# Filler matrix products on the tensor engine around the opening modulation products, the layer boundary and the routing step

A Trainium2 kernel in raw Bass, reviewed for correctness before it was run.

## The reference

~~~python
import jax, jax.numpy as jnp
from jax import lax
import numpy as np
D_MODEL = 1024
BATCH = 1
SEQ = 128
DEPTH = 2
DEC_BATCH = 1
DEC_SEQ = 256
PAST_LEN = 128
GRID_W = 64
N_Q_HEADS = 8
N_KV_HEADS = 2
GQA_GROUP = N_Q_HEADS // N_KV_HEADS
HEAD_DIM = 64
AXIS_DIM = HEAD_DIM // 2
ATTN_WIDTH = N_Q_HEADS * HEAD_DIM
KV_WIDTH = N_KV_HEADS * HEAD_DIM
ROPE_THETA = 10000.0
Q_BLOCK = 128
HGRN_HEADS = 4
HGRN_K = 128
HGRN_V = 128
HGRN_WIDTH = HGRN_HEADS * HGRN_K
HGRN_CHUNK = 64
N_EXPERTS = 16
N_GROUPS = 4
EXPERTS_PER_GROUP = N_EXPERTS // N_GROUPS
TOP_K = 2
D_FF = 512
EPS = 1e-6
IN_WIDTHS = (ATTN_WIDTH, KV_WIDTH, KV_WIDTH, HGRN_WIDTH, HGRN_WIDTH, HGRN_WIDTH, HGRN_WIDTH, HGRN_WIDTH, D_MODEL, D_MODEL)
IN_COLS = ATTN_WIDTH + 2 * KV_WIDTH + 5 * HGRN_WIDTH + 2 * D_MODEL
kernel_name = 'hybrid_gqa_hgrn2_moe_diffusion_step'
F32 = jnp.float32
def split_points():
    pts, acc = [], 0
    for w in IN_WIDTHS[:-1]:
        acc += w
        pts.append(acc)
    return pts
def rms_norm(x, w):
    xf = x.astype(F32)
    y = xf * lax.rsqrt(jnp.mean(xf * xf, axis=-1, keepdims=True) + EPS)
    return (y * w.astype(F32)).astype(x.dtype)
def modulation(silu_cond, w_mod_l, b_mod_l):
    m = silu_cond @ w_mod_l + b_mod_l
    return jnp.split(m[:, None, :], 6, axis=-1)
def modulate(x, w, shift, scale):
    return rms_norm(x, w) * (1 + scale) + shift
def axial_rope_tables(n_tokens):
    rows = n_tokens // GRID_W
    row_ids = jnp.repeat(jnp.arange(rows), GRID_W).astype(F32)
    col_ids = jnp.tile(jnp.arange(GRID_W), rows).astype(F32)
    inv_freq = ROPE_THETA ** (-jnp.arange(0, AXIS_DIM, 2, dtype=F32) / AXIS_DIM)
    ang_r = row_ids[:, None] * inv_freq[None, :]
    ang_c = col_ids[:, None] * inv_freq[None, :]
    ang = jnp.concatenate([ang_r, ang_r, ang_c, ang_c], axis=-1)
    return jnp.cos(ang), jnp.sin(ang)
def apply_axial_rope(x, cos, sin):
    quarter = AXIS_DIM // 2
    def rot_half(u):
        return jnp.concatenate([-u[..., quarter:], u[..., :quarter]], axis=-1)
    rotated = jnp.concatenate([rot_half(x[..., :AXIS_DIM]), rot_half(x[..., AXIS_DIM:])], axis=-1)
    return (x.astype(F32) * cos + rotated.astype(F32) * sin).astype(x.dtype)
def block_attention(q, k, v):
    b, hkv, g, t, hd = q.shape
    nb = t // Q_BLOCK
    qb = q.reshape(b, hkv, g, nb, Q_BLOCK, hd).transpose(3, 0, 1, 2, 4, 5)
    kf, vf = k.astype(F32), v.astype(F32)
    scale = hd ** -0.5
    def one_block(qblk):
        s = jnp.einsum('bhgqd,bhkd->bhgqk', qblk.astype(F32), kf) * scale
        p = jax.nn.softmax(s, axis=-1)
        return jnp.einsum('bhgqk,bhkd->bhgqd', p, vf).astype(q.dtype)
    out = lax.map(one_block, qb)
    return out.transpose(1, 2, 3, 0, 4, 5).reshape(b, hkv * g, t, hd)
def hgrn_chunk_scan(q, k, v, log_f, s0):
    b, h, t, _ = q.shape
    dv = v.shape[-1]
    nc = t // HGRN_CHUNK
    def to_chunks(a):
        return a.reshape(b, h, nc, HGRN_CHUNK, a.shape[-1]).transpose(2, 0, 1, 3, 4).astype(F32)
    incl = jnp.tril(jnp.ones((HGRN_CHUNK, HGRN_CHUNK), dtype=bool))[:, :, None]
    def step(state, blk):
        qc, kc, vc, gc = blk
        bcum = jnp.cumsum(gc, axis=2)
        o_inter = jnp.einsum('bhck,bhkv->bhcv', qc * jnp.exp(bcum), state)
        diff = bcum[:, :, :, None, :] - bcum[:, :, None, :, :]
        decay = jnp.exp(jnp.where(incl, diff, -jnp.inf))
        scores = jnp.einsum('bhtk,bhsk,bhtsk->bhts', qc, kc, decay)
        o_intra = jnp.einsum('bhts,bhsv->bhtv', scores, vc)
        b_last = bcum[:, :, -1:, :]
        k_dec = kc * jnp.exp(b_last - bcum)
        new_state = jnp.exp(b_last[:, :, 0, :])[..., None] * state + jnp.einsum('bhsk,bhsv->bhkv', k_dec, vc)
        return new_state, o_inter + o_intra
    s_final, o = lax.scan(step, s0.astype(F32), (to_chunks(q), to_chunks(k), to_chunks(v), to_chunks(log_f)))
    return o.transpose(1, 2, 0, 3, 4).reshape(b, h, t, dv), s_final
def layer_lower_bounds(lb_logits):
    p = jax.nn.softmax(lb_logits.astype(F32), axis=0)
    return jnp.cumsum(p, axis=0) - p[0:1]
def hgrn_branch(h_q, h_ff, h_fb, h_i, h_g, lb_f, lb_b, hnorm_w, s0_f, s0_b):
    b, t, _ = h_q.shape
    def heads(a, d):
        return a.reshape(b, t, HGRN_HEADS, d).transpose(0, 2, 1, 3)
    q = heads(jax.nn.silu(h_q.astype(F32)), HGRN_K) * (HGRN_K ** -0.5)
    v = heads(h_i.astype(F32), HGRN_V)
    def gates(hf, lb):
        f = lb + (1.0 - lb) * jax.nn.sigmoid(hf.astype(F32))
        return heads(1.0 - f, HGRN_K), heads(jnp.log(f), HGRN_K)
    k_f, lf_f = gates(h_ff, lb_f)
    k_b, lf_b = gates(h_fb, lb_b)
    o_f, s_f = hgrn_chunk_scan(q, k_f, v, lf_f, s0_f)
    def flip(a):
        return jnp.flip(a, axis=2)
    o_b, s_b = hgrn_chunk_scan(flip(q), flip(k_b), flip(v), flip(lf_b), s0_b)
    o = o_f + flip(o_b)
    o = rms_norm(o, hnorm_w) * jax.nn.silu(heads(h_g.astype(F32), HGRN_V))
    o = o.transpose(0, 2, 1, 3).reshape(b, t, HGRN_WIDTH).astype(h_q.dtype)
    return o, s_f, s_b
def token_mixer(h, lw, rope, ctx):
    b, t, _ = h.shape
    a_q, a_k, a_v, h_q, h_ff, h_fb, h_i, h_g, g_attn, g_hgrn = jnp.split(h @ lw['w_in'], split_points(), axis=-1)
    q = rms_norm(a_q.reshape(b, t, N_Q_HEADS, HEAD_DIM), lw['q_norm']).transpose(0, 2, 1, 3)
    k = rms_norm(a_k.reshape(b, t, N_KV_HEADS, HEAD_DIM), lw['k_norm']).transpose(0, 2, 1, 3)
    v = a_v.reshape(b, t, N_KV_HEADS, HEAD_DIM).transpose(0, 2, 1, 3)
    if ctx is None:
        keys, vals = k, v
        s0_f = jnp.zeros((b, HGRN_HEADS, HGRN_K, HGRN_V), F32)
        s0_b = jnp.zeros((b, HGRN_HEADS, HGRN_K, HGRN_V), F32)
    else:
        ctx_k, ctx_v, s0_f, s0_b = ctx
        cos, sin = rope
        q = apply_axial_rope(q, cos, sin)
        k = apply_axial_rope(k, cos, sin)
        keys = jnp.concatenate([k, ctx_k.astype(k.dtype)], axis=2)
        vals = jnp.concatenate([v, ctx_v.astype(v.dtype)], axis=2)
    attn = block_attention(q.reshape(b, N_KV_HEADS, GQA_GROUP, t, HEAD_DIM), keys, vals)
    attn = attn.transpose(0, 2, 1, 3).reshape(b, t, ATTN_WIDTH)
    rec, s_f, s_b = hgrn_branch(h_q, h_ff, h_fb, h_i, h_g, lw['lb_f'], lw['lb_b'], lw['hnorm'], s0_f, s0_b)
    merged = (jax.nn.sigmoid(g_attn) * (attn @ lw['w_br_attn'])
              + jax.nn.sigmoid(g_hgrn) * (rec @ lw['w_br_hgrn']))
    return merged @ lw['w_out'], (k, v, s_f, s_b)
def moe_ffn(h, lw):
    b, t, d = h.shape
    xt = h.reshape(b * t, d)
    scores = jax.nn.sigmoid((xt @ lw['w_router']).astype(F32))
    sel = scores + lw['b_router'].astype(F32)
    grp_score = lax.top_k(sel.reshape(-1, N_GROUPS, EXPERTS_PER_GROUP), TOP_K)[0].sum(-1)
    best = jnp.argmax(grp_score, axis=-1)
    in_group = (jnp.arange(N_EXPERTS) // EXPERTS_PER_GROUP)[None, :] == best[:, None]
    _, idx = lax.top_k(jnp.where(in_group, sel, -jnp.inf), TOP_K)
    w = jnp.take_along_axis(scores, idx, axis=-1)
    w = w / jnp.sum(w, axis=-1, keepdims=True)
    gates = jnp.sum(jax.nn.one_hot(idx, N_EXPERTS, dtype=F32) * w[..., None], axis=1)
    act = jax.nn.silu(jnp.einsum('nd,edf->nef', xt, lw['w_gate'])) * jnp.einsum('nd,edf->nef', xt, lw['w_up'])
    y = jnp.einsum('nef,efd->nd', act * gates[..., None].astype(act.dtype), lw['w_down'])
    return y.reshape(b, t, d)
def run_layer(x, silu_cond, lw, rope, ctx):
    sh1, sc1, g1, sh2, sc2, g2 = modulation(silu_cond, lw['w_mod'], lw['b_mod'])
    out, ctx_tensors = token_mixer(modulate(x, lw['norm1'], sh1, sc1), lw, rope, ctx)
    x = x + g1 * out
    x = x + g2 * moe_ffn(modulate(x, lw['norm2'], sh2, sc2), lw)
    return x, ctx_tensors
def setup_inputs(seed: int = 0) -> dict:
    key = jax.random.key(seed)
    ks = jax.random.split(key, 32)
    def nrm(k, shape, scale=1.0):
        return jax.random.normal(k, shape, F32) * scale
    return {
        'x_prompt': nrm(ks[0], (BATCH, SEQ, D_MODEL)),
        'x_sample': nrm(ks[1], (DEC_BATCH, DEC_SEQ, D_MODEL)),
        'cache_k': nrm(ks[2], (DEC_BATCH, DEPTH, N_KV_HEADS, PAST_LEN, HEAD_DIM)),
        'cache_v': nrm(ks[3], (DEC_BATCH, DEPTH, N_KV_HEADS, PAST_LEN, HEAD_DIM)),
        'state_fwd': nrm(ks[4], (DEC_BATCH, DEPTH, HGRN_HEADS, HGRN_K, HGRN_V), 0.5),
        'state_bwd': nrm(ks[5], (DEC_BATCH, DEPTH, HGRN_HEADS, HGRN_K, HGRN_V), 0.5),
        'c': nrm(ks[6], (DEC_BATCH, D_MODEL)),
        'c_ctx': nrm(ks[7], (D_MODEL,)),
        'norm1_w': 1.0 + nrm(ks[8], (DEPTH, D_MODEL), 0.02),
        'norm2_w': 1.0 + nrm(ks[9], (DEPTH, D_MODEL), 0.02),
        'w_mod': nrm(ks[10], (DEPTH, D_MODEL, 6 * D_MODEL), 0.5 * D_MODEL ** -0.5),
        'b_mod': nrm(ks[11], (DEPTH, 6 * D_MODEL), 0.02),
        'w_in': nrm(ks[12], (DEPTH, D_MODEL, IN_COLS), D_MODEL ** -0.5),
        'q_norm_w': 1.0 + nrm(ks[13], (DEPTH, HEAD_DIM), 0.02),
        'k_norm_w': 1.0 + nrm(ks[14], (DEPTH, HEAD_DIM), 0.02),
        'hgrn_lb_fwd': 1.0 + nrm(ks[15], (DEPTH, HGRN_WIDTH), 0.1),
        'hgrn_lb_bwd': 1.0 + nrm(ks[16], (DEPTH, HGRN_WIDTH), 0.1),
        'hgrn_norm_w': 1.0 + nrm(ks[17], (DEPTH, HGRN_V), 0.02),
        'w_br_attn': nrm(ks[18], (DEPTH, ATTN_WIDTH, D_MODEL), ATTN_WIDTH ** -0.5),
        'w_br_hgrn': nrm(ks[19], (DEPTH, HGRN_WIDTH, D_MODEL), HGRN_WIDTH ** -0.5),
        'w_out': nrm(ks[20], (DEPTH, D_MODEL, D_MODEL), D_MODEL ** -0.5),
        'w_router': nrm(ks[21], (D_MODEL, N_EXPERTS), D_MODEL ** -0.5),
        'b_router': nrm(ks[22], (N_EXPERTS,), 0.01),
        'w_exp_gate': nrm(ks[23], (DEPTH, N_EXPERTS, D_MODEL, D_FF), D_MODEL ** -0.5),
        'w_exp_up': nrm(ks[24], (DEPTH, N_EXPERTS, D_MODEL, D_FF), D_MODEL ** -0.5),
        'w_exp_down': nrm(ks[25], (DEPTH, N_EXPERTS, D_FF, D_MODEL), D_FF ** -0.5),
    }
def reference(x_prompt, x_sample, cache_k, cache_v, state_fwd, state_bwd, c, c_ctx,
              norm1_w, norm2_w, w_mod, b_mod, w_in, q_norm_w, k_norm_w, hgrn_lb_fwd, hgrn_lb_bwd,
              hgrn_norm_w, w_br_attn, w_br_hgrn, w_out, w_router, b_router,
              w_exp_gate, w_exp_up, w_exp_down):
    lb_f_all = layer_lower_bounds(hgrn_lb_fwd)
    lb_b_all = layer_lower_bounds(hgrn_lb_bwd)
    def layer_weights(l):
        return {'norm1': norm1_w[l], 'norm2': norm2_w[l], 'w_mod': w_mod[l], 'b_mod': b_mod[l],
                'w_in': w_in[l], 'q_norm': q_norm_w[l], 'k_norm': k_norm_w[l],
                'lb_f': lb_f_all[l], 'lb_b': lb_b_all[l], 'hnorm': hgrn_norm_w[l],
                'w_br_attn': w_br_attn[l], 'w_br_hgrn': w_br_hgrn[l], 'w_out': w_out[l],
                'w_router': w_router, 'b_router': b_router,
                'w_gate': w_exp_gate[l], 'w_up': w_exp_up[l], 'w_down': w_exp_down[l]}
    silu_ctx = jax.nn.silu(c_ctx)[None, :]
    xp = x_prompt
    ks_out, vs_out, sf_out, sb_out = [], [], [], []
    for l in range(DEPTH):
        xp, (kc, vc, sf, sb) = run_layer(xp, silu_ctx, layer_weights(l), None, None)
        ks_out.append(kc)
        vs_out.append(vc)
        sf_out.append(sf)
        sb_out.append(sb)
    new_cache_k = jnp.stack(ks_out, axis=1)
    new_cache_v = jnp.stack(vs_out, axis=1)
    new_state_fwd = jnp.stack(sf_out, axis=1)
    new_state_bwd = jnp.stack(sb_out, axis=1)
    rope = axial_rope_tables(x_sample.shape[1])
    silu_c = jax.nn.silu(c)
    xs = x_sample
    for l in range(DEPTH):
        ctx = (cache_k[:, l], cache_v[:, l], state_fwd[:, l], state_bwd[:, l])
        xs, _ = run_layer(xs, silu_c, layer_weights(l), rope, ctx)
    return (xp, xs, new_cache_k, new_cache_v, new_state_fwd, new_state_bwd)
_drawn_inputs = setup_inputs
def setup_inputs(seed=0):
    import zlib
    import numpy as np
    out = dict(_drawn_inputs(seed))
    spreads = {}
    factors = {'cache_k': 3.142,
     'state_fwd': 8.0,
     'state_bwd': 8.0,
     'norm1_w': 2.798,
     'q_norm_w': 8.0,
     'k_norm_w': 2.86,
     'hgrn_norm_w': 4.239}
    for name, (base, spread) in spreads.items():
        noise = np.random.default_rng([zlib.crc32(name.encode()), seed]).standard_normal(out[name].shape)
        drawn = base * np.exp(spread * noise) if base else spread * noise
        out[name] = __import__('jax').numpy.asarray(drawn.astype(out[name].dtype))
    for name, factor in factors.items():
        out[name] = (out[name] * factor).astype(out[name].dtype)
    return out
~~~

## The kernel before

This version passed the check below.

Parts that the change does not touch are left out, as marked.

~~~python
from contextlib import ExitStack
import numpy as np
import concourse.bass as bass
from concourse import mybir
F32 = mybir.dt.float32
I32 = mybir.dt.int32
U8 = mybir.dt.uint8
ALU = mybir.AluOpType
ACT = mybir.ActivationFunctionType
AX = mybir.AxisListType
P = 128
D = 1024
KC = D // P
NT = 3
TOK = NT * P
DEPTH = 2
NQ, NKV, HD = 8, 2, 64
HH, HK = 4, 128
SEG = HH * NT
NE, NG, EPG = 16, 4, 4
FF = 512
BLK = 64
EPS = 1e-6
GRID_W = 64
ROPE_THETA = 10000.0
MAX_EXTRA = 12
YROWS = (NE + MAX_EXTRA) * BLK
XROWS = YROWS + BLK
FAR = 10000.0
NLOAD = NE - 2
MODS = 12
MOD_FIRST = 4
MOD_BEHIND = {"hq": 4, "fb": 6}
MOD_LEV = 8
COL_MODS = [0, 1, 2, 3, 12, 13, 14, 15]
ROW_MODS = [m for m in range(DEPTH * MODS) if m not in COL_MODS]
# ... lines 37 to 45 left out
MIX_UNITS = [mix_units(L) for L in range(DEPTH)]
MIX_SLOTS = 4
NU = [len(u) for u in MIX_UNITS]
UNIT_NO = [{u: n for n, u in enumerate(units)} for units in MIX_UNITS]
LAST_GROUP = {"q": NT - 1, "kv": NT - 1, "hq": HH - 1, "ff": HH - 1, "fb": HH - 1, "i": NT - 1, "g": NT - 1,
# ... lines 51 to 75 left out
GROUPS = [groups(L) for L in range(DEPTH)]
ALL_GROUPS = [(L, g) for L in range(DEPTH) for g in GROUPS[L]]
GROUP_NO = {lg: n for n, lg in enumerate(ALL_GROUPS)}
# ... lines 79 to 85 left out
UNIT_SLOT = [unit_slots(L)[0] for L in range(DEPTH)]
SLOT_LOADS = [[UNIT_SLOT[L].count(s) for s in range(9)] for L in range(DEPTH)]
EXPERT_LOADS = [8] * 3 + [7] * 3 + [1] * 3
FIRST_EXPERTS = [sorted(range(MIX_SLOTS), key=lambda s: unit_slots(L)[1][s]) + [4, 5] for L in range(DEPTH)]
def held_before(L, n):
    return max(i for i in range(n) if UNIT_SLOT[L][i] == UNIT_SLOT[L][n])
ATT_STEPS = 4 * NT
ATT_AT = {g: k for k, g in enumerate([("hq", 3)] + [("ff", h) for h in range(HH)] + [("fb", h) for h in range(HH)]
                                     + [("i", t) for t in range(NT)] + [("g", 0), ("g", 1)])}
NLEV = 7
LEV_STEPS = NLEV + 1
LEV_TILES = LEV_STEPS * NT
O_BANK = (6, 7, 2)
SMALL_LOADS = 16 * 9
X0 = 16 * (XROWS // P + 1)
VPE, VDVE = 7, 7
V0 = VPE - 1
C_ID, C_TRI, C_ONE, C_IOTA, C_E64, C_OB, C_BEFORE, C_COS, C_SIN, C_SEL = 0, 128, 256, 384, 448, 464, 480, 496, 624, 752
NCONST = 784
def shape_constants():
# ... lines 106 to 120 left out
    sign = np.tile(np.repeat([-1.0, 1.0], 16), 2).astype(np.float32)
# ... lines 122 to 131 left out
def build(nc, a, o):
    y_prompt, y_sample, new_k, new_v, new_sf, new_sb = o
    mod_scr = nc.dram_tensor("mod_scr", [DEPTH, 2, 6 * D], F32, kind="Internal").ap()
    x_scr = nc.dram_tensor("x_scr", [XROWS, D], F32, kind="Internal").ap()
    with ExitStack() as ctx:
        def sb(name, shape, dt=F32):
            return ctx.enter_context(nc.sbuf_tensor(name, shape, dt))
        def sem(name):
            return ctx.enter_context(nc.semaphore(name))
# ... lines 141 to 148 left out
        gen = hT_gen[:, KC * TOK:KC * TOK + 9240]
        const = sb("const", [P, NCONST])
        masks = sb("masks", [P, LEV_STEPS, P], U8)
        prow = sb("prow", [48, P])
# ... lines 153 to 169 left out
        nov = sb("nov", [1, NE], I32)
        ident = const[:, C_ID:C_ID + P]
        tri = const[:, C_TRI:C_TRI + P]
        ones = const[:, C_ONE:C_ONE + P]
        iota = const[:, C_IOTA:C_IOTA + BLK]
        S = ring[:, 4:6, :].rearrange("p a b -> p (a b)")
        Q = S[:, 0:1536].rearrange("p (t c) -> p t c", t=NT)
# ... lines 177 to 182 left out
        PT = S[:, 7168:7936].rearrange("p (u k) -> p u k", u=2)
        AT = S[:, 1536:3072].rearrange("p (s t) -> p s t", s=SEG)
        E = [S[:, 3072:4608], S[:, 4608:6144]]
        orow = E[1].rearrange("p (t c) -> p t c", t=NT)
        MB = modb[:, 0:2].rearrange("p a b c -> p (a b c)")
        attnT = MB[:, 0:1536].rearrange("p (r t) -> p r t", r=4)
        W = [S[:, 6144:7680], MB[:, 1536:3072]]
        LR = (E, W)
# ... lines 191 to 221 left out
        CT = [g(TOK) for _ in range(2)]
# ... lines 223 to 233 left out
        pG = [ctx.enter_context(nc.psum_tensor(f"pG{i}", [P, 512], F32)) for i in range(2)]
        pS = ctx.enter_context(nc.psum_tensor("pS", [P, 2, 512], F32))
        pX = [ctx.enter_context(nc.psum_tensor(f"pX{i}", [P, 512], F32)) for i in range(4)]
# ... lines 237 to 365 left out
        EVAC = {
# ... lines 367 to 389 left out
        def _(sp):
# ... lines 391 to 395 left out
            sp.dma_start(prow[32:48, :], a["norm1_w"].rearrange("l (k c) -> (l k) c", k=KC)).then_inc(setup_in, 16)
            sp.dma_start(const[:, :], a["consts"]).then_inc(setup_in, 16)
            ov = sp.alloc_register("sp_further")
            sp.reg_mov(ov, 0)
# ... lines 400 to 430 left out
            for L in range(DEPTH):
# ... lines 432 to 472 left out
                def behind(p, c0, c):
                    n, e, s0 = p * 2 + c0, p * 2 + c, 3 * ((c + 1) % 2)
                    sp.wait_ge(e_gate, p * 2 + (L * NE + c0 + 1))
                    further_done(n, gate_and_up=True)
                    expert(L, e, s0, 0)
                    sp.wait_ge(e_up, p * 2 + (L * NE + c0 + 1))
# ... lines 479 to 498 left out
        def _(pool):
# ... lines 500 to 517 left out
            for L in range(DEPTH):
# ... lines 519 to 537 left out
                for n in range(2 * NT):
# ... lines 539 to 548 left out
                    if t > 0:
                        link(last)
                        cos = const[:, C_COS + HD * (t - 1):C_COS + HD * t]
                        sin = const[:, C_SIN + HD * (t - 1):C_SIN + HD * t].rearrange("p (a b c) -> p a b c", a=2, b=2)
                        A = scratch[:, 0:HD * heads].rearrange("p (h d) -> p h d", h=heads)
                        B = scratch[:, 512:512 + HD * heads].rearrange("p (h d) -> p h d", h=heads)
# ... lines 555 to 616 left out
        def _(act):
# ... lines 618 to 705 left out
            for L in range(DEPTH):
# ... lines 707 to 804 left out
                act.reg_mov(further_l, 0)
                def expert_of(p, c, load=True):
                    n = p * 2 + (L * NE + c)
                    b = c % 2
# ... lines 809 to 845 left out
        def _(dve):
# ... lines 847 to 1010 left out
            for L in range(DEPTH):
# ... lines 1012 to 1171 left out
                def ranks(out, x, n):
# ... lines 1173 to 1176 left out
                    b4 = cmp2[:, 0:16 * n].rearrange("p (n j i) -> p n j i", j=4, i=4)
                    before = const[:, C_BEFORE:C_BEFORE + 16]
                    dve.tensor_tensor(a4, xi, xj, ALU.is_gt)
                    link(dve.tensor_tensor(b4, xi, xj, ALU.is_equal))
# ... lines 1181 to 1216 left out
                link(dve.tensor_tensor(ovs, ovs, novf, ALU.subtract))
                link(dve.scalar_tensor_tensor(ob, ovs, float(BLK), const[:, C_OB:C_OB + NE], ALU.mult, ALU.add))
                link(dve.scalar_tensor_tensor(t3(idxa), t3(pos), float(BLK), bc(ob, [P, NT, NE], 1),
                                              ALU.is_ge, ALU.mult))
                link(dve.tensor_tensor(idxa, idxa, pos, ALU.add))
                link(dve.tensor_tensor(t3(idxa), t3(idxa), bc(const[:, C_E64:C_E64 + NE], [P, NT, NE], 1), ALU.add))
                for c, oh in enumerate((oh0, oh1)):
                    link(dve.tensor_tensor(t48, idxa, oh, ALU.mult))
# ... lines 1225 to 1254 left out
                    if n > 0:
                        dve.wait_ge(e_CTp, n)
                    dve.tensor_scalar(posx, posm[:, :, e], -float(BLK), None, ALU.add)
                    slot_weights(lambda t: posm[:, t, e:e + 1], lambda t: gate[:, t, e:e + 1]).then_inc(e_Pw, 1)
                    if e > 0:
                        added(L, e - 1, 0)
                    if last:
                        added(L, e - 1, 1)
                    dve.wait_ge(e_up, n + 1)
                    dve.wait_ge(e_silu, n + 2)
                    dve.tensor_tensor(by_pairs(actb), pairs(bank[3][:, 0:256]), pairs(gsil),
                                      ALU.mult).then_inc(e_act, 1)
                    if e > 0 and not last:
                        added(L, e - 1, 1, halves=(0,))
                    dve.wait_ge(e_aTp, n + 1)
                    dve.tensor_copy(aT_dst(aT), aT_src(5)).then_inc(e_aT, 1)
                    if e > 0 and not last:
                        added(L, e - 1, 1, halves=(1,))
                    if 0 < e < NE - 1:
                        dve.wait_ge(e_xTp, NLOAD * L + e)
                        dve.tensor_copy(xT_view(xT[1 - e % 2]), xT_src(4)).then_inc(e_xT, 1)
                    if last:
                        added(L, e - 1, 2)
                    dve.wait_ge(e_down, n + 1)
                    y_scale(ysb, 0).then_inc(e_yc, 1)
                    if n > 0:
                        dve.wait_ge(e_comb, NT * n)
                    y_scale(ysb, 1).then_inc(e_yl, 1)
                    if e > 0 and not last:
                        added(L, e - 1, 2)
                    further_of(e)
                dve.wait_ge(gate_in, 16 * 6 * (L + 1))
                for e in range(NE):
                    expert_of(e)
            for t in range(NT):
                last_rows(DEPTH - 1, t)
        @block.tensor
        def _(pe):
            def transpose(out, in_, n=P):
                return pe.transpose(out, in_, ident[0:n, 0:n])
            def unit_in(L, name):
                s, n = landed_n(L, name)
                pe.wait_ge(landed[s], n)
                if name[0] in ("wba", "wbh"):
                    return ring[:, s, :].rearrange("p (k n) -> p k n", k=4)
                return ring[:, s, :].rearrange("p (k n) -> p k n", k=KC)
            def bank_read(n):
                L, (kind, i) = ALL_GROUPS[n]
                s, count = EVAC[kind](L, i)
                pe.wait_ge(s, count)
            def start_group(L, name):
                n = gno(L, name)
                if n >= 2:
                    bank_read(n - 2)
                return bank[n % 2]
            def finish_group(ins):
                ins.then_inc(group, 1)
            def mod(L, m):
                w = unit_in(L, ("mod", m))
                ps = start_group(L, ("mod", m))
                if m == 0:
                    pe.wait_ge(layer_in, 16 * DEPTH)
                for k in range(KC // 4):
                    for q in range(4):
                        pe.matmul(ps[32 * q:32 * q + 32, :], cst[:, 2 * q + k, :, :].rearrange("p c r -> p (c r)"),
                                  w[:, 2 * q + k, :], start=(k == 0), stop=False)
                for q in range(4):
                    r = 4 * (m % MODS) + q
                    ins = pe.matmul(ps[32 * q:32 * q + 32, P * q:P * (q + 1)], ident[:, r:r + 1].broadcast_to([P, 32]),
                                    brow[:, m // MODS, :], start=False, stop=True)
                finish_group(ins)
            def mod_sum(L, m):
                ps = start_group(L, ("ms", m))
                pe.wait_ge(mod_evac, m + 1)
                r = 32 * (m % 2)
                finish_group(pe.matmul(ps[r:r + 32, :], const[:, C_SEL:C_SEL + 32], mod_parts(m),
                                       start=True, stop=True))
            def mods_behind(L, kind):
                if L == 0 and kind in MOD_BEHIND:
                    m = MOD_BEHIND[kind]
                    mod(L, m)
                    mod(L, m + 1)
                    mod_sum(L, m)
                    mod_sum(L, m + 1)
            def mod_cols(L, m):
                ps = start_group(L, ("mc", m))
                pe.wait_ge(mod_evac, m + 1)
                for c in range(4):
                    ins = pe.matmul(ps[:, 2 * c:2 * c + 2], mod_parts(m)[:, P * c:P * (c + 1)],
                                    const[:, C_SEL:C_SEL + 32:16], start=True, stop=True)
                finish_group(ins)
            def rows(L, name, w, width, t):
                ps = start_group(L, name)
                for k in range(KC):
                    ins = pe.matmul(ps[:, 0:width], hT[:, k, t * P:(t + 1) * P], w[:, k, 0:width],
                                    start=(k == 0), stop=(k == KC - 1))
                finish_group(ins)
            def cols(L, name, w, c0, src, nk):
                ps = start_group(L, name)
                for k in range(nk):
                    ins = pe.matmul(ps[:, 0:TOK], w[:, k, c0:c0 + P], src[:, k, :], start=(k == 0), stop=(k == nk - 1))
                finish_group(ins)
            def norm_turn(n, t):
                pe.wait_ge(h_ready, NT * n + t + 1)
                for hf in range(2):
                    for c in range(4):
                        k = 4 * hf + c
                        ins = transpose(bank[2 + 2 * t + hf][:, P * c:P * (c + 1)], hrow[:, t, P * k:P * (k + 1)])
                    ins.then_inc(hT_made, 1)
            def logits(L, t):
                pe.wait_ge(hT_v, NT * (2 * L + 1) + t + 1)
                pe.wait_ge(hT_a, NT * (2 * L + 1) + t + 1)
                for k in range(KC):
                    ins = pe.matmul(bank[2][0:NE, P * t:P * (t + 1)], wr[:, k, :], hT[:, k, P * t:P * (t + 1)],
                                    start=(k == 0), stop=(k == KC - 1))
                return ins
            def att(L, k):
                if k < ATT_STEPS:
                    r, t = k // NT, k % NT
                    k0, nk = (0, P) if t == 0 else (P, 3 * P)
                    if k >= 1:
                        pe.wait_ge(at_exp, 2 * (ATT_STEPS * L + k))
                    for u in range(2):
                        ins = pe.matmul(bank[2 + u][:, 0:nk], qTa[64 * u:64 * u + 64, r, t * P:(t + 1) * P],
                                        kT[64 * u:64 * u + 64, r // 2, k0:k0 + nk], start=True, stop=True)
                    ins.then_inc(at_scores, 1)
                if 1 <= k <= ATT_STEPS:
                    nb = 1 if (k - 1) % NT == 0 else 3
                    pe.wait_ge(at_prob, ATT_STEPS * L + k)
                    if k >= 2:
                        pe.wait_ge(at_PTv, ATT_STEPS * L + k - 1)
                        pe.wait_ge(at_PTa, ATT_STEPS * L + k - 1)
                    for u in range(2):
                        for b in range(nb):
                            ins = transpose(bank[4 + u][:, P * b:P * (b + 1)], prob[:, (k - 1) % 2, u, P * b:P * (b + 1)])
                    ins.then_inc(at_PT, 1)
                if k >= 2:
                    kk = k - 2
                    r, t = kk // NT, kk % NT
                    blocks = [0] if t == 0 else [1, 2, 3]
                    pe.wait_ge(at_PTv, ATT_STEPS * L + kk + 1)
                    pe.wait_ge(at_PTa, ATT_STEPS * L + kk + 1)
                    if kk >= 1:
                        pe.wait_ge(at_outv, ATT_STEPS * L + kk)
                    g0 = HD * (r // 2)
                    for u in range(2):
                        for i, b in enumerate(blocks):
                            ins = pe.matmul(bank[6][64 * u:64 * u + 64, 0:P], Vt[:, b, g0:g0 + HD],
                                            PT[:, u, P * i:P * (i + 1)], start=(i == 0), stop=(i == len(blocks) - 1))
                    ins.then_inc(at_out, 1)
            def lev(L, s):
                pe.wait_ge(lv_W, LEV_STEPS * L + s + 1)
                for t in range(NT):
                    u = NT * s + t
                    if u >= 4:
                        pe.wait_ge(lv_mask, LEV_TILES * L + u - 3)
                    for h in range(HH):
                        c = (h * NT + t) * P
                        lhs = LR[s % 2][0][:, c:c + P]
                        rhs = (LR[s % 2][1] if s > 0 else qh)[:, c:c + P]
                        ins = pe.matmul(bank[2 + u % 4][:, P * h:P * (h + 1)], lhs, rhs, start=True, stop=True)
                    ins.then_inc(lv_mm, 1)
            def kd(L, i):
                d, t = i // 2, ((0, 1), (0, 2))[i // 2][i % 2]
                pe.wait_ge(fin_W, 4 * L + 2)
                pe.wait_ge(lv_mask, LEV_TILES * (L + 1))
                for h in range(HH):
                    c = (h * NT + t) * P
                    ins = transpose(bank[2 + i][:, P * h:P * (h + 1)], E[d][:, c:c + P])
                ins.then_inc(kd_T, 1)
            def block64(dst_gate, dst_up, x, wg, wu):
                last = []
                for dst, w in ((dst_gate, wg), (dst_up, wu)):
                    if w is None:
                        continue
                    for k in range(KC):
                        for hf in range(2):
                            ins = pe.matmul(dst[64 * hf:64 * hf + 64, 0:256], x[:, k, :], w[:, k, 256 * hf:256 * (hf + 1)],
                                            start=(k == 0), stop=(k == KC - 1))
                    last.append(ins)
                return last[-1]
            def gather01(dst, hf):
                for k in range(4):
                    for t in range(NT):
                        ins = pe.matmul(dst[:, P * k:P * (k + 1)], hrow[:, t, P * (4 * hf + k):P * (4 * hf + k + 1)],
                                        Pm[:, t, :, :].rearrange("p e s -> p (e s)"), start=(t == 0), stop=(t == NT - 1))
                return ins
            def down64(dst, x, w):
                for k in range(4):
                    for hf in range(2):
                        ins = pe.matmul(dst[64 * hf:64 * hf + 64, :], x[:, k, :], w[:, k, 512 * hf:512 * (hf + 1)],
                                        start=(k == 0), stop=(k == 3))
                return ins
            def turn(dst, src, n, c0=0):
                for c in range(c0, n):
                    ins = transpose(dst[:, P * c:P * (c + 1)], src[:, P * c:P * (c + 1)])
                return ins
            further = pe.alloc_register("pe_further")
            pe.reg_mov(further, 0)
            pe.sem_inc(v_pe, V0)
            pe.wait_ge(setup_in, 16 * 6)
            pe.wait_ge(prow_silu, 1)
            transpose(bank[2][:, 0:48], prow[:, :], 48).then_inc(prow_T, 1)
            pe.wait_ge(cst_ready, 1)
            for L in range(DEPTH):
                if L == 0:
                    for m in range(MOD_FIRST):
                        mod(L, m)
                        if m == 2:
                            for t in range(NT):
                                norm_turn(2 * L, t)
                        mod_cols(L, m)
                w = None
                for t in range(NT):
                    if L > 0:
                        norm_turn(2 * L, t)
                    pe.wait_ge(hT_v, NT * 2 * L + t + 1)
                    pe.wait_ge(hT_a, NT * 2 * L + t + 1)
                    if w is None:
                        w = unit_in(L, ("q", 0))
                    rows(L, ("q", t), w, 512, t)
                w = unit_in(L, ("kv", 0))
                for t in range(NT):
                    rows(L, ("kv", t), w, 256, t)
                w = unit_in(L, ("hq", 0))
                for h in range(HH - 1):
                    cols(L, ("hq", h), w, P * h, hT, KC)
                for t in range(NT):
                    pe.wait_ge(qk_ready, 2 * NT * L + t + 1)
                    turn(bank[2 + t], Q[:, t, :], 4).then_inc(qk_T, 1)
                pe.wait_ge(qk_ready, 2 * NT * (L + 1))
                pe.wait_ge(ctx_in, 16 * 5 * (L + 1))
                for gk in range(NKV):
                    for b in range(4):
                        ins = transpose(bank[5 + gk][:, P * b:P * (b + 1)],
                                        Kd[:, b, gk, :, :].rearrange("p u d -> p (u d)"))
                    ins.then_inc(qk_T, 1)
                cols(L, ("hq", HH - 1), w, P * (HH - 1), hT, KC)
                pe.wait_ge(qT_ready, NT * (L + 1))
                pe.wait_ge(kT_ready, NKV * (L + 1))
                att(L, 0)
                mods_behind(L, "hq")
                for kind in ("ff", "fb"):
                    w = unit_in(L, (kind, 0))
                    for h in range(HH):
                        cols(L, (kind, h), w, P * h, hT, KC)
                        att(L, ATT_AT[(kind, h)])
                    mods_behind(L, kind)
                for kind in ("i", "g"):
                    w = unit_in(L, (kind, 0))
                    for t in range(NT):
                        rows(L, (kind, t), w, 512, t)
                        if (kind, t) in ATT_AT:
                            att(L, ATT_AT[(kind, t)])
                    mods_behind(L, kind)
                pe.wait_ge(at_outv, ATT_STEPS * (L + 1))
                for j in range(KC):
                    if j % 4 == 0:
                        w = unit_in(L, ("ga", j // 4))
                    cols(L, ("ga", j), w, P * (j % 4), hT, KC)
                    m = MOD_LEV * (L + 1) + j
                    if j > 0:
                        (mod_cols if m - 1 in COL_MODS else mod_sum)(L, m - 1)
                    lev(L, j)
                    mod(L, m)
                (mod_cols if m in COL_MODS else mod_sum)(L, m)
                w = unit_in(L, ("wba", 0))
                for j in range(KC):
                    cols(L, ("wba", j), w, P * j, attnT, 4)
                    if j == 1:
                        for i in range(4):
                            kd(L, i)
                    if j == 2:
                        pe.wait_ge(vrow_ready, NT * (L + 1))
                        for d, b, i, t in ((0, 2, 0, 0), (1, 4, 2, 0), (0, 3, 1, 1), (1, 5, 3, 2)):
                            pe.wait_ge(kd_Tv, 4 * (L + 1))
                            for h in range(HH):
                                ins = pe.matmul(bank[b][:, P * h:P * (h + 1)], kdT[d][:, i % 2, P * h:P * (h + 1)],
                                                v_rows[:, t, P * h:P * (h + 1)], start=True, stop=True)
                            ins.then_inc(st_mm, 1)
                    if j == 3:
                        pe.wait_ge(fin_W, 4 * (L + 1))
                        for t in range(NT):
                            if t > 0:
                                pe.wait_ge(st_ready, 4 * (L + 1))
                            for h in range(HH):
                                sgm = h * NT + t
                                out = bank[O_BANK[t]][:, P * h:P * (h + 1)]
                                ins = pe.matmul(out, AT[:, sgm, :], v_rows[:, t, P * h:P * (h + 1)], start=True,
                                                stop=(t == 0))
                                if t > 0:
                                    s_f, s_b = (St, St2) if t == 1 else (St2, St)
                                    pe.matmul(out, W[1][:, sgm * P:(sgm + 1) * P], s_f[:, 0, h, :], start=False, stop=False)
                                    ins = pe.matmul(out, W[0][:, sgm * P:(sgm + 1) * P], s_b[:, 1, h, :], start=False,
                                                    stop=True)
                            ins.then_inc(o_mm, 1)
                for t in range(NT):
                    pe.wait_ge(o_ready, NT * L + t + 1)
                    turn(bank[3 + t], orow[:, t, :], 4).then_inc(o_T, 1)
                pe.wait_ge(rec_ready, NT * (L + 1))
                wh = unit_in(L, ("gh", 0))
                wb = None
                for j in range(KC):
                    if j == 4:
                        wh = unit_in(L, ("gh", 1))
                    cols(L, ("gh", j), wh, P * (j % 4), hT, KC)
                    if wb is None:
                        wb = unit_in(L, ("wbh", 0))
                    cols(L, ("wbh", j), wb, P * j, recT, HH)
                pe.wait_ge(merged, KC * (L + 1))
                w = [None, None]
                for n in range(2 * NT):
                    i, t = n % 2, n // 2
                    if t == 0:
                        w[i] = unit_in(L, ("wo", i))
                    ps = start_group(L, ("wo", n))
                    for k in range(KC):
                        ins = pe.matmul(ps, mergedS[:, k, t * P:(t + 1) * P], w[i][:, k, :], start=(k == 0),
                                        stop=(k == KC - 1))
                    finish_group(ins)
                    if n >= 2 * (NT - 1):
                        norm_turn(2 * L + 1, i)
                logits(L, 0)
                logits(L, 1)
                norm_turn(2 * L + 1, NT - 1)
                logits(L, NT - 1).then_inc(rt_log, 1)
                pe.wait_ge(rt_logv, L + 1)
                for t in range(NT):
                    ins = transpose(bank[3][:, NE * t:NE * (t + 1)], rlog[0:NE, P * t:P * (t + 1)], NE)
                ins.then_inc(rt_T, 1)
                pe.wait_ge(rt_sel, L + 1)
                for t in range(NT + 1):
                    before = list(range(min(t, NT)))
                    for i, tt in enumerate(before):
                        ins = pe.matmul(bank[4][:, NE * t:NE * (t + 1)], ones, selm[:, NE * tt:NE * (tt + 1)],
                                        start=(i == 0), stop=(t == NT and i == NT - 1))
                    if t < NT:
                        ins = pe.matmul(bank[4][:, NE * t:NE * (t + 1)], tri, selm[:, NE * t:NE * (t + 1)],
                                        start=(t == 0), stop=True)
                ins.then_inc(rt_pos, 1)
                pe.wait_ge(e_P, L + 1)
                for i in range(2):
                    bank_read(gno(L, GROUPS[L][-1]) - i)
                for hf in range(2):
                    gather01(bank[4 * hf], hf).then_inc(e_gather, 1)
                pe.wait_ge(e_xT01, 2 * (L + 1))
                def weighted_turn(src):
                    for t in range(NT):
                        ins = transpose(bank[6][:, P * t:P * (t + 1)], src[:, t, :])
                    return ins
                def add_products(t, banks, weights_T, y):
                    for hf in range(2):
                        ins = pe.matmul(bank[banks[hf]], weights_T[64 * hf:64 * hf + 64, P * t:P * (t + 1)],
                                        y[64 * hf:64 * hf + 64, min(t, 1), :], start=True, stop=True)
                    return ins
                def expert_before(p, c, t, banks=(0, 7)):
                    n = p * 2 + (L * NE + c)
                    if t == 0:
                        pe.wait_ge(e_CT, n)
                        pe.wait_ge(e_yc, n)
                        pe.wait_ge(v_dve, pe.snap(further) * VDVE + 1)
                    if t == 1:
                        pe.wait_ge(e_yl, n)
                    if banks == (0, 7) and (L, c, t) != (0, 1, 0):
                        pe.wait_ge(e_xadd, p * (2 * NT) + (NT * (NE - 1) * L + NT * (c - 1) + t))
                    add_products(t, banks, CT[(c - 1) % 2], ysb).then_inc(e_comb, 1)
                def expert_of(p, c, turned=True, last=False):
                    n = p * 2 + (L * NE + c)
                    b = c % 2
                    s0, nth = ((0, 0), (3, 0), (6, 0), (0, p + 1), (3, p + 1))[c]
                    wg, wu = (weights[s0 + i].rearrange("p (k n) -> p k n", k=KC) for i in range(2))
                    wd = weights[s0 + 2].rearrange("p (k n) -> p k n", k=4)
                    if last:
                        expert_before(p, c, 0)
                    pe.wait_ge(landed[s0], landed_e(L, s0, nth))
                    pe.wait_ge(e_silu, n + 1)
                    block64(bank[2], None, xT[b], wg, None).then_inc(e_gate, 1)
                    if c > 0:
                        expert_before(p, c, 1 if last else 0)
                    pe.wait_ge(landed[s0 + 1], landed_e(L, s0 + 1, nth))
                    pe.wait_ge(e_act, n + 1)
                    block64(None, bank[3], xT[b], None, wu).then_inc(e_up, 1)
                    if c > 0:
                        expert_before(p, c, 2 if last else 1)
                    if turned:
                        pe.wait_ge(x_got[1 - b], p * 32 + (NLOAD // 2 * 32 * L + 32 * ((c + 1) // 2)))
                        turn(bank[4], xrow[1 - b], 2)
                    pe.wait_ge(e_Pw, n + 1)
                    if c > 0 or L > 0:
                        pe.wait_ge(e_CT, n)
                    weighted_turn(Pw).then_inc(e_CTp, 1)
                    pe.wait_ge(e_act, n + 2)
                    turn(bank[5], actb, 2).then_inc(e_aTp, 1)
                    if turned:
                        turn(bank[4], xrow[1 - b], 4, 2).then_inc(e_xTp, 1)
                    pe.wait_ge(e_aT, n + 1)
                    pe.wait_ge(landed[s0 + 2], landed_e(L, s0 + 2, nth))
                    if c > 0 or L > 0:
                        pe.wait_ge(e_yl, n)
                    down64(bank[1], aT, wd).then_inc(e_down, 1)
                    if c > 0 and not last:
                        expert_before(p, c, 2)
                    pe.wait_ge(route_ready, L + 1)
                    more = pe.value_load(nov[0:1, bass.ds(p * 2 + c, 1)], min_val=0, max_val=5)
                    with pe.If(more > 0):
                        with pe.Fori(0, more):
                            done = pe.snap(further)
                            pe.wait_ge(xo_first, 32 * (L + 1))
                            pe.wait_ge(xo_got, done * 32 + 1)
                            pe.wait_ge(v_dve, done * VDVE + 1)
                            turn(bank[5], xrow_o, 4).then_inc(v_pe, 1)
                            pe.wait_ge(v_dve, done * VDVE + 2)
                            block64(bank[2], bank[3], xT[b], wg, wu).then_inc(v_pe, 1)
                            pe.wait_ge(v_dve, done * VDVE + 3)
                            pe.wait_ge(e_CT, n + 1)
                            weighted_turn(Pw)
                            turn(bank[5], actb, 2).then_inc(v_pe, 1)
                            pe.wait_ge(v_dve, done * VDVE + 4)
                            pe.wait_ge(e_yl, n + 1)
                            down64(bank[1], aT, wd).then_inc(v_pe, 1)
                            pe.wait_ge(v_act, done * 2 + 2)
                            pe.wait_ge(v_dve, done * VDVE + 5)
                            if c > 0 or L > 0:
                                pe.wait_ge(e_xadd, p * (2 * NT) + (NT * (NE - 1) * L + NT * c))
                            for t, banks in enumerate(((2, 3), (5, 6), (0, 7))):
                                add_products(t, banks, CT[1 - b], ysb_o).then_inc(v_pe, 1)
                            pe.wait_ge(v_dve, done * VDVE + 6)
                            pe.reg_add(further, further, 1)
                    if turned:
                        pe.wait_ge(e_xT, p * 2 + (NLOAD * L + c))
                for c in range(3):
                    expert_of(0, c, c > 0)
                with pe.Fori(0, 6) as p:
                    expert_of(p, 3)
                    expert_of(p, 4)
                expert_of(6, 3, False, True)
                for t, banks in enumerate(((0, 7), (4, 5), (6, 1))):
                    expert_before(6, 4, t, banks)
_INS = ["x_prompt", "x_sample", "cache_k", "cache_v", "state_fwd", "state_bwd", "c", "c_ctx", "norm1_w", "norm2_w",
        "w_mod", "b_mod", "w_in", "q_norm_w", "k_norm_w", "hgrn_lb_fwd", "hgrn_lb_bwd", "hgrn_norm_w", "w_br_attn",
        "w_br_hgrn", "w_out", "w_router", "b_router", "w_exp_gate", "w_exp_up", "w_exp_down"]
_OUTS = [(1, P, D), (1, 2 * P, D), (1, DEPTH, NKV, P, HD), (1, DEPTH, NKV, P, HD),
         (1, DEPTH, HH, HK, HK), (1, DEPTH, HH, HK, HK)]
def kernel(**inputs):
# ... lines 1699 to 1704 left out
    def given(name, a):
        arrays[f"in_{name}_dram"] = a
        aps[name] = nc.dram_tensor(f"in_{name}_dram", a.shape, _mybir.dt.from_np(a.dtype), kind="ExternalInput").ap()
# ... lines 1708 to 1712 left out
    outs = [nc.dram_tensor(f"out_{i}_dram", s, F32, kind="ExternalOutput").ap() for i, s in enumerate(_OUTS)]
# ... lines 1714 to 1717 left out
~~~

## The change

The change tries to keep the tensor engine's clock from dropping while it waits on weights, row norms or routing work. A helper, `idle_products(n, b)`, issues `n` full 128x128x512 products of constants into a PSUM bank whose contents are meant to be free. It is called before each of the four opening modulation products, at the start of layer 1, and twice around the router. The results are never read, so the arithmetic of the kernel should stay the same.

~~~diff
--- before.py
+++ after.py
@@ -1360,8 +1360,11 @@
                     for c in range(4):
                         k = 4 * hf + c
                         ins = transpose(bank[2 + 2 * t + hf][:, P * c:P * (c + 1)], hrow[:, t, P * k:P * (k + 1)])
                     ins.then_inc(hT_made, 1)
+            def idle_products(n, b):
+                for _ in range(n):
+                    pe.matmul(bank[b], ident, const[:, 0:512], start=True, stop=True)
             def logits(L, t):
                 pe.wait_ge(hT_v, NT * (2 * L + 1) + t + 1)
                 pe.wait_ge(hT_a, NT * (2 * L + 1) + t + 1)
                 for k in range(KC):
@@ -1456,10 +1459,13 @@
             pe.wait_ge(prow_silu, 1)
             transpose(bank[2][:, 0:48], prow[:, :], 48).then_inc(prow_T, 1)
             pe.wait_ge(cst_ready, 1)
             for L in range(DEPTH):
-                if L == 0:
+                if L > 0:
+                    idle_products(10, 2)
+                else:
                     for m in range(MOD_FIRST):
+                        idle_products(7 if m == 0 else 3, 7)
                         mod(L, m)
                         if m == 2:
                             for t in range(NT):
                                 norm_turn(2 * L, t)
@@ -1575,14 +1581,16 @@
                     if n >= 2 * (NT - 1):
                         norm_turn(2 * L + 1, i)
                 logits(L, 0)
                 logits(L, 1)
+                idle_products(3, 5)
                 norm_turn(2 * L + 1, NT - 1)
                 logits(L, NT - 1).then_inc(rt_log, 1)
                 pe.wait_ge(rt_logv, L + 1)
                 for t in range(NT):
                     ins = transpose(bank[3][:, NE * t:NE * (t + 1)], rlog[0:NE, P * t:P * (t + 1)], NE)
                 ins.then_inc(rt_T, 1)
+                idle_products(5, 5)
                 pe.wait_ge(rt_sel, L + 1)
                 for t in range(NT + 1):
                     before = list(range(min(t, NT)))
                     for i, tt in enumerate(before):
~~~

## The check

The check is the build for the chip, then a run in the instruction-level simulator with its race detector on. The run must end, and the outputs must be finite and agree with the reference within bounds. The ways it can end:

A. it passes
B. a data race: two accesses to the same memory (SBUF, PSUM or DRAM) that nothing orders, a PSUM bank conflict among them
C. a semaphore race: a wait that different increments can meet, or an increment or clear that is not ordered with a wait and can change what the wait sees
D. deadlock or hang: instructions wait on each other for ever, whether the build finds the cycle, the simulator stops, or the run times out
E. NaN or inf turns up in an output or on the way
F. wrong values: finite, but they differ from the reference by more than the check allows
G. a read of memory that was never written or still holds another tile's data, or an access out of bounds
H. the build refuses the kernel: no space, an operand or instruction that the hardware rules do not allow, or a check of the builder such as low-precision accumulation
I. the chip stops the program with an error

## The review, before the run

**Operands and build.** `pe.matmul(bank[b], ident, const[:, 0:512], start=True, stop=True)` is fp32 with a 128x512 output, which is exactly one 2 KiB bank. `const` arrives in one DMA, counted in `setup_in`. PE passes `pe.wait_ge(setup_in, 16 * 6)` before any filler. Columns 0 to 511 lie inside `NCONST` = 784 and are finite. Safe.

**Semaphores.** The helper increments nothing and waits on nothing, so `group`, `hT_made` and `landed` keep their counts. No new wait cycle appears. What matters is whether each target bank is free, because the helper has no guard of its own.

**Layer start, bank 2.** The last user in layer 0 is the gate product of expert 15. ACT's read of it is behind `e_silu`. DVE waits `e_silu, n + 2` before it increments `e_act`, and PE waits `e_act, n + 2` before `turn(bank[5], actb, 2)`. If the overflow loop ran, its bank 2 product is covered by `v_dve, done * VDVE + 6`. The closing products use banks (0,7), (4,5) and (6,1). `norm_turn(2, 0)` writes bank 2 only later on PE. Safe.

**Router, bank 5, three products.** `norm_turn(2L+1, 1)` fills banks 4 and 5. `logits(L, 1)` waits for both `hT_v` and `hT_a` to reach `NT * (2 * L + 1) + 2`, so both banks are evacuated. The following `norm_turn(..., 2)` uses banks 6 and 7. Safe.

**Router, bank 5, five products.** The live banks are 2 (logits), 3 (turned logits), 4 (positions), and then 0 and 4 (gather). Bank 5 next takes the `actb` turn. Safe.

**Opening modulation, bank 7.** This is the place that deserves the least trust.
- The calls run before `mod(L, m)` for m = 0, 1, 2, 3.
- At m = 0, 1, 2 nothing lives in bank 7, because `mod` and `mod_cols` use `bank[n % 2]`.
- At m = 2, after `mod`, the code runs `norm_turn(2 * L, t)` for t = 0, 1, 2.
- `norm_turn` writes `bank[2 + 2 * t + hf]`. With t = 2, hf = 1 that is `bank[7]`, holding the transposed hidden chunks k = 4..7 of the last token tile.
- The next trip, m = 3, begins with `idle_products(3, 7)`. `start=True` overwrites all 128x512 words with `const[:, 0:512]`.

Between that transpose and the filler, PE executes only `mod_cols(0, 2)`. Its waits are the evacuation of group `mc1` (two groups back) and `mod_evac >= 3`. Neither says that bank 7 has been read. PE's waits on `hT_v` and `hT_a` come only after the m loop.

**When the reader comes.** Its code is not shown. `COL_MODS` holds mods 0 to 3, the shift and scale of the first norm, and `mod_cols` lays them along partitions. They are therefore most likely applied per partition when the transposed rows leave PSUM.

Chunks k = 4..7 cover columns 512 to 1023, so they need shift mod 1 and scale mod 3. Scale mod 3 exists only after `mod_cols(0, 3)`, which PE issues after the filler. On that reading the evacuation is ordered behind the filler through `group`. No race exists, and the reader deterministically picks up constants.

Half the features of the last 128 sample tokens then enter layer 0 wrong but finite, and attention and the reverse scan carry this to the other sample tokens.

If the evacuation were instead a plain copy released by `hT_made`, nothing would order it against the PE write, and the detector would report bank 7 as a race. The earlier version was sound because PE left banks 2 to 7 alone until those waits.

**Numerics elsewhere.** NaN is unlikely, because the constants are finite and the modulated rows stay moderate.

Chances: A 5%, B 25%, C 1%, D 1%, E 1%, F 64%, G 1%, H 1%, I 1%.
Forecast: F.

## The result

The version produced NaN or inf.

~~~text
NonfiniteError: dt.float32@hT_gen_set+4608:[[12312, 128], [1, 1536]]_acted has 6035 nonfinite elements, 3.069559733072917%
~~~

## The repair

A later version passed the same check. Against the failing version:

~~~diff
--- before.py
+++ after.py
@@ -1458,19 +1458,20 @@
             pe.wait_ge(setup_in, 16 * 6)
             pe.wait_ge(prow_silu, 1)
             transpose(bank[2][:, 0:48], prow[:, :], 48).then_inc(prow_T, 1)
             pe.wait_ge(cst_ready, 1)
             for L in range(DEPTH):
                 if L > 0:
                     idle_products(10, 2)
                 else:
                     for m in range(MOD_FIRST):
-                        idle_products(7 if m == 0 else 3, 7)
+                        if m < MOD_FIRST - 1:
+                            idle_products(7 if m == 0 else 3, 7)
                         mod(L, m)
                         if m == 2:
                             for t in range(NT):
                                 norm_turn(2 * L, t)
                         mod_cols(L, m)
                 w = None
                 for t in range(NT):
                     if L > 0:
                         norm_turn(2 * L, t)
~~~

## Why

**The fault.** The failing filler is the last trip of `idle_products(7 if m == 0 else 3, 7)`, the one at m = 3. PE's order in the opening loop is:

1. m = 2: `idle_products(3, 7)`, then `mod(0, 2)`.
2. Still m = 2: `norm_turn(2 * L, t)` for t = 0, 1, 2. Its target is `bank[2 + 2 * t + hf]`, so t = 2, hf = 1 fills `bank[7]` with hidden chunks k = 4..7 of the last token tile.
3. `mod_cols(0, 2)`.
4. m = 3: `idle_products(3, 7)`, then `mod(0, 3)` and `mod_cols(0, 3)`.
5. Only after the loop does PE wait on `hT_v` and `hT_a`.

Nothing PE executes between steps 2 and 4 tells it that bank 7 has been read. The filler uses `start=True` over all 512 columns with `ident` as stationary operand, so the bank then holds `const[:, 0:512]`.

**From constants to a nonfinite value.** Column block c of the bank is chunk 4 + c, and the column within the block is a token. The last block, columns 384 to 511, is chunk 7. There the transposed activations become the table at `C_IOTA` = 384 (64 wide), then `C_E64` = 448, `C_OB` = 464, `C_BEFORE` = 480 and the start of `C_COS` = 496.

`C_E64` is added to a slot position to form a row index, so it very likely holds 64·e, up to 960. The tables appear to be the same on every partition, so a token in that range has all 128 features of chunk 7 near one large v.

The reference scales `norm1_w` by 2.798 and draws `w_in` with deviation 1/32. A gate preactivation for that token then has a deviation of about v · 2.8 · √128 / 32, close to v. Hundreds, of either sign, are normal.

In layer 0 the lower bound is zero, because `jnp.cumsum(p, axis=0) - p[0:1]` subtracts row 0 from itself. So f is a bare sigmoid. In fp32 it underflows for a preactivation below roughly -100, and `jnp.log(f)` is then minus infinity. A form that goes through exp(-x) would overflow instead.

**The message.** It names a [128, 1536] view with row step 12312 = 3072 + 9240, the width that `gen` implies for `hT_gen`. If the offset 4608 counts elements, it lies 1536 past the start of `gen`. The width 1536 is 4 heads by 384 tokens, and `_acted` suggests the output of an activation. The count 6035 equals about 11.8 tokens of 512 gate features. That is the size expected if some 32 tokens have on average a little over a third of their preactivations far negative. This is an estimate; no run isolates it.

**The repair.** `if m < MOD_FIRST - 1:` drops the filler at m = 3 only. The remaining bank 7 fillers, at m = 0, 1 and 2, all precede the transposes into bank 7. This cures the fault, since PE again leaves bank 7 alone until the `hT_v` and `hT_a` waits. The fillers into banks 2 and 5 are unchanged in the version that passed, so they played no part.

**Not settled.** The evacuation of bank 7 and the gate code lie in lines left out. One point stays open: which activation made the first bad element.

## On a chip

The fault would do harm on a chip too: PE writes land in program order, and a `start=True` product replaces the data whether or not it has been read, as the Trainium skill's "PSUM — Partial Sum Buffer" states. If nothing orders the evacuation against the filler, the same page adds a bank collision where the two overlap in time, with wrong data and an error status. No chip run is shown.

## The review in hindsight

The review found the cause: the m = 3 filler writing bank 7 after `norm_turn` for t = 2 had filled it and before PE had any sign that it was read. It chose F at 64% and gave E 1%.

The step that went wrong is "NaN is unlikely, because the constants are finite and the modulated rows stay moderate", along with "wrong but finite". It had already written that the bank would hold `const[:, 0:512]`, but it did not look at which tables lie in those columns or how large they are.

The offsets are printed: `C_IOTA` 384, `C_E64` 448 and `C_OB` 464 all fall inside 512. The use of `C_E64` as a row offset next to `float(BLK)` strongly suggests that its entries reach hundreds.

The reference shows the exposed function, `jnp.log(f)` with f = `lb + (1.0 - lb) * jax.nn.sigmoid(...)`, and the layer 0 bound is exactly zero. Following one large token through `w_in` to that logarithm would have shown, in the reference's form, an underflow to zero and an infinity.

## What to carry to other kernels

When filler work with discarded results is added, list for every trip of its loop what lives in the target bank at that moment. A bank that is free on the first trips may be filled in the middle of the loop.
Once a buffer is known to be overwritten, write down the actual replacement values and carry them to the first log, exp or division. Finite garbage of a few hundred can be enough to make a sigmoid underflow and its logarithm infinite.
